# A change to a kernel

A Trainium2 kernel in raw Bass for eight cores. Each change is traced through the code before it is run; then its result is given, and at the end why.

## The inputs

From the reference program:

~~~python
D_MODEL = 1024
BATCH = 16
SEQ = 256
DEPTH = 1
DEC_BATCH = 8
DEC_SEQ = 1024
PAST_LEN = 512
GRID_W = 64
N_DIFF_HEADS = 6
DIFF_HEAD_DIM = 64
DIFF_V_DIM = 2 * DIFF_HEAD_DIM
N_FOURIER_HEADS = 4
FOURIER_HEAD_DIM = 64
D_FOURIER = N_FOURIER_HEADS * FOURIER_HEAD_DIM
D_ATTN = N_DIFF_HEADS * DIFF_V_DIM
D_MIX = D_FOURIER + D_ATTN
D_QK = N_DIFF_HEADS * 2 * DIFF_HEAD_DIM
D_IN = D_FOURIER + 2 * D_QK + D_ATTN
D_FF = 2816
CONV_W = 3
ROPE_THETA = 10000.0
EPS = 1e-6
Q_BLOCK = 128
def setup_inputs(seed: int = 0) -> dict:
    key = jax.random.key(seed)
    ks = jax.random.split(key, 26)
    f32 = jnp.float32
    def nrm(k, shape, s):
        return jax.random.normal(k, shape, f32) * s
    return {
        'x_prompt': nrm(ks[0], (BATCH, SEQ, D_MODEL), 1.0),
        'x_sample': nrm(ks[1], (DEC_BATCH, DEC_SEQ, D_MODEL), 1.0),
        'cache_k': nrm(ks[2], (DEC_BATCH, DEPTH, N_DIFF_HEADS, PAST_LEN, 2, DIFF_HEAD_DIM), 1.0),
        'cache_v': nrm(ks[3], (DEC_BATCH, DEPTH, N_DIFF_HEADS, PAST_LEN, DIFF_V_DIM), 1.0),
        'c': nrm(ks[4], (DEC_BATCH, D_MODEL), 1.0),
        'c_ctx': nrm(ks[5], (D_MODEL,), 1.0),
        'norm1_g': 1.0 + nrm(ks[6], (DEPTH, D_MODEL), 0.02),
        'norm2_g': 1.0 + nrm(ks[7], (DEPTH, D_MODEL), 0.02),
        'w_ada': nrm(ks[8], (DEPTH, D_MODEL, 6 * D_MODEL), 0.5 * D_MODEL ** -0.5),
        'b_ada': nrm(ks[9], (DEPTH, 6 * D_MODEL), 0.02),
        'w_in': nrm(ks[10], (DEPTH, D_MODEL, D_IN), D_MODEL ** -0.5),
        'q_norm_g': 1.0 + nrm(ks[11], (DEPTH, DIFF_HEAD_DIM), 0.02),
        'k_norm_g': 1.0 + nrm(ks[12], (DEPTH, DIFF_HEAD_DIM), 0.02),
        'lam_q1': nrm(ks[13], (DEPTH, DIFF_HEAD_DIM), 0.1),
        'lam_k1': nrm(ks[14], (DEPTH, DIFF_HEAD_DIM), 0.1),
        'lam_q2': nrm(ks[15], (DEPTH, DIFF_HEAD_DIM), 0.1),
        'lam_k2': nrm(ks[16], (DEPTH, DIFF_HEAD_DIM), 0.1),
        'subln_g': 1.0 + nrm(ks[17], (DEPTH, DIFF_V_DIM), 0.02),
        'w_out': nrm(ks[18], (DEPTH, D_MIX, D_MODEL), D_MIX ** -0.5),
        'w_gate': nrm(ks[19], (DEPTH, D_MODEL, D_FF), D_MODEL ** -0.5),
        'w_up': nrm(ks[20], (DEPTH, D_MODEL, D_FF), D_MODEL ** -0.5),
        'conv_w': nrm(ks[21], (DEPTH, CONV_W, D_FF), CONV_W ** -0.5),
        'conv_b': nrm(ks[22], (DEPTH, D_FF), 0.02),
        'w_down': nrm(ks[23], (DEPTH, D_FF, D_MODEL), D_FF ** -0.5),
    }
~~~

## The kernel

This version passes the check below. Parts that the changes do not touch are left out, as marked.

~~~python
import numpy as np
import ml_dtypes
import concourse.bass as bass
import concourse.mybir as mybir
from concourse.bass_utils import run_bass_kernel_spmd
from contextlib import ExitStack
F32 = mybir.dt.float32
BF16 = mybir.dt.bfloat16
AF = mybir.ActivationFunctionType
ALU = mybir.AluOpType
D = 1024
H = 6
DFF = 2816
NFC = DFF // 128
EPS = 1e-6
LAM_INIT = 0.8 - 0.6 * 1.0
# ... lines 17 to 19 left out
V_BADA, V_N1, V_N2, V_CS, V_CC, V_CW, V_CB, V_QG, V_KG, V_SG = 0, 48, 56, 64, 72, 80, 146, 168, 169, 170
def build_nc():
    nc = bass.Bass("TRN2", target_bir_lowering=False)
    def din(name, shape, dt=F32):
        return nc.dram_tensor(name, list(shape), dt, kind="ExternalInput").ap()
    def dout(name, shape, dt=F32):
        return nc.dram_tensor(name, list(shape), dt, kind="ExternalOutput").ap()
    xT = din("xT", [128, 3, 8, 512])
    ck = din("ck", [128, H, 512])
# ... lines 29 to 34 stand in the diff
    w_gate = din("w_gate", [NFC, 128, 8, 128])
    w_up = din("w_up", [NFC, 128, 8, 128])
    w_down = din("w_down", [8, 128, NFC, 128])
    c_bf = din("c_bf", [128, 4, 128], BF16)
    c_rope = din("c_rope", [128, 2, 1024])
    c_dftc = din("c_dftc", [128, 1026], BF16)
    c_dfts = din("c_dfts", [128, 4, 1024], BF16)
    c_dftp = din("c_dftp", [128, 2, 512], BF16)
    yT = dout("yT", [128, 3, 8, 512])
    nkT = dout("nkT", [128, H, 512])
    nv = dout("nv", [2, H, 256, 128])
    es = ExitStack()
    with es:
        def sb(name, shape, dt=F32):
            return es.enter_context(nc.sbuf_tensor(name, list(shape), dt))
        def sem(name):
            return es.enter_context(nc.semaphore(name))
        ps_all = es.enter_context(nc.psum_tensor("ps_all", [128, 4096], F32))
        def bank(i, n=512, off=0):
            return ps_all[:, i * 512 + off: i * 512 + off + n]
        vec = sb("vec", [128, NV])
        cbf = sb("cbf", [128, 4, 128], BF16)
        blk64, ones_bf, ident, perm = cbf[:, 0, :], cbf[:, 1, :], cbf[:, 2, :], cbf[:, 3, :]
        mods = sb("mods", [128, 6, 8, 2])
        G1 = sb("G1", [128, 8, 2])
# ... lines 60 to 65 stand in the diff
        xh = sb("xh", [128, 2], BF16)[:]
        uh = sb("uh", [1, 256], BF16)[:]
        dftp = sb("dftp", [128, 2, 512], BF16)[:]
        R0 = 73728
        ARENA_BYTES = R0 + 131456
        arena = sb("arena", [128, ARENA_BYTES // 4])
        def carve(off, shape, dt=F32):
            n = 1
            for s_ in shape[1:]:
                n *= s_
# ... lines 76 to 83 left out
            elif len(shape) == 4:
# ... lines 85 to 88 left out
        mixT = hT
# ... lines 90 to 92 left out
        lamb = carve(R0 + 125216, [128, 256])
# ... lines 94 to 125 left out
        w_r = [carve(oS + i * 2048, [128, 4, 128]) for i in range(2)]
        oS += 2 * 2048
        on_r = [carve(oS + i * 1024, [128, 4, 128], BF16) for i in range(2)]
# ... lines 129 to 135 left out
        tsc = [carve(oS + i * 128 + 112, [128, 4]) for i in range(2)]
# ... lines 137 to 144 left out
        NX = 3
# ... lines 146 to 151 left out
        NGU = 6
        t1x_r = [carve(R0 + 42272 + i * 2048, [128, 512]) for i in range(3)]
        t1f = [carve(R0 + 67584 + i * 6144, [128, NTOK]) for i in range(2)]
        wg_r = [carve(R0 + 79872 + i * 4096, [128, 8, 128], BF16) for i in range(NGU)]
        wu_r = [carve(R0 + 79872 + i * 4096 + 2048, [128, 8, 128], BF16) for i in range(NGU)]
# ... lines 157 to 164 stand in the diff
        d_win = [sem("d_win%d" % i) for i in range(5)]
        d_win0b, d_win1b = sem("d_win0b"), sem("d_win1b")
        d_xr = [sem("d_xr%d" % i) for i in range(3)]
        d_rope, d_dftc, d_dftp, d_dfts, d_vc, d_wout, d_ck = [
            sem("d_" + n) for n in ("rope", "dftc", "dftp", "dfts", "vc", "wout", "ck")]
        d_nk = [sem("d_nk%d" % i) for i in range(2)]
        d_nv = [sem("d_nv%d" % i) for i in range(2)]
        d_gux = [sem("d_gux%d" % i) for i in range(NX)]
        d_gu = [sem("d_gu%d" % i) for i in range(NGU)]
        d_wd = [sem("d_wd%d" % i) for i in range(8)]
        d_y = sem("d_y")
        s_eps, s_cexp, s_pre = sem("s_eps"), sem("s_cexp"), sem("s_pre")
        ada_mm, ada_ev, s_G = sem("ada_mm"), sem("ada_ev"), sem("s_G")
        sq1_ok, ss1_mm, ln1_ok, rs1_ok = sem("sq1_ok"), sem("ss1_mm"), sem("ln1_ok"), sem("rs1_ok")
        xn_ok, h_d, h_a = sem("xn_ok"), sem("h_d"), sem("h_a")
        pj_mm, xf_cp, sq_ok, ms_mm = sem("pj_mm"), sem("xf_cp"), sem("sq_ok"), sem("ms_mm")
        ln_ok, rs_ok, qn_ok, cast_ok = sem("ln_ok"), sem("rs_ok"), sem("qn_ok"), sem("cast_ok")
        rot_mm, t1_ok, t2_ok, qk_ok, kc_ok = sem("rot_mm"), sem("t1_ok"), sem("t2_ok"), sem("qk_ok"), sem("kc_ok")
        v_mm, v_eva, v_evd, v_cast = sem("v_mm"), sem("v_eva"), sem("v_evd"), sem("v_cast")
        xr_ok, xh_ok, uh_mm, uh_ok = sem("xr_ok"), sem("xh_ok"), sem("uh_mm"), sem("uh_ok")
        h_p = sem("h_p")
        fu_mm, fu_eva, fu_evd = sem("fu_mm"), sem("fu_eva"), sem("fu_evd")
        fs_mm, fs_b, fs_t, fs_ok = sem("fs_mm"), sem("fs_b"), sem("fs_t"), sem("fs_ok")
        f2_mm, f2_eva, f2_evd = sem("f2_mm"), sem("f2_eva"), sem("f2_evd")
        qk_mm, e_ok, av_mm, s_ones = sem("qk_mm"), sem("e_ok"), sem("av_mm"), sem("s_ones")
# ... lines 190 to 196 stand in the diff
        gx_mm, ux_mm, t1x_a, cvx_ok, six_ok, uTx_ok = (
            sem("gx_mm"), sem("ux_mm"), sem("t1x_a"), sem("cvx_ok"), sem("six_ok"), sem("uTx_ok"))
        g_mm, u_mm, t1_a, cv_ok = sem("g_mm"), sem("u_mm"), sem("t1_a"), sem("cv_ok")
        si_ok, uT_ok, dn_mm, y_ok = sem("si_ok"), sem("uT_ok"), sem("dn_mm"), sem("y_ok")
        n1_blocks = (2, 0, 1)
# ... lines 202 to 216 left out
        def kst_unit(hh):
            return order.index((8 + hh, 2))
# ... lines 219 to 237 left out
        groups = []
        for hh in range(H):
            groups.append(("s", hh, 0))
            groups.append(("p", hh, 1024))
        for hh in range(H):
            groups.append(("s", hh, 512))
        NG = len(groups)
        aun = []
        for gi, (kind, hh, q0) in enumerate(groups):
            nt = 12 if kind == "s" else 2
            for ti in range(nt):
                aun.append((gi, ti, ti == 0, ti == nt - 1))
# ... lines 250 to 252 left out
        end_step = [0] * NG
        u_next = 0
        while u_next < NA:
            t = len(av_at)
            here = []
            while u_next < NA and u_next <= t - 2 and len(here) < (2 if t - u_next > 2 else 1):
                gi, ti, first, last = aun[u_next]
                if first and gi > 0 and t < end_step[gi - 1] + 2:
                    break
                if last:
                    end_step[gi] = t
                here.append(u_next)
                u_next += 1
# ... lines 266 to 272 stand in the diff
        p_last = [g for g in range(NG) if groups[g][0] == "p"][-1]
# ... lines 274 to 307 stand in the diff
        u_p = max(u for u in range(NA) if groups[aun[u][0]][0] == "p")
        fin_order = sorted([(end_step[g] + 0.5, "ev", g) for g in range(NG)]
# ... lines 310 to 316 stand in the diff
                           + [(ss_parts[2] + 3.5 + 1.5 * k, "h2", k) for k in range(8)])
        pool_order = sorted([(end_step[g] + 2.5, "sq", g) for g in range(NG)]
                            + [(ada_step[n - 4] + 0.9, "wa", n) for n in range(4, 16)]
                            + [(ada_step[15] + 0.9, "wout", 0)]
                            + [(ada_step[15] + 2 + f, "gux", f) for f in range(NX)])
        def k_tile(g, ti, p_):
            kind, hh, q0 = groups[g]
            if kind == "p":
                return kT_p[:, hh, 256 * p_ + ti * 128: 256 * p_ + (ti + 1) * 128]
            if ti >= 8:
                return kT_cache[:, hh, (ti - 8) * 128:(ti - 7) * 128]
            return kT_s[:, hh, ti * 128:(ti + 1) * 128]
        def q_cols(g, c0, n):
            kind, hh, q0 = groups[g]
            if kind == "p":
                return qT_p[:, hh, c0:c0 + n]
            return qT_s[:, hh, q0 + c0:q0 + c0 + n]
        def v_tile(g, ti, qb):
            kind, hh, q0 = groups[g]
            if kind == "p":
                return V_own[:, 8 + 2 * (qb // 2) + ti, hh, 0:129]
# ... lines 338 to 369 left out
        def pe_program(h):
            def ada_part(j, slots, landed, bk):
                for qq in range(4):
                    h.wait_ge(landed[qq], 16)
                    for c2 in range(2):
                        c = 2 * qq + c2
                        for k in range(8):
                            ins = h.matmul(bank(bk, 2, 2 * c), slots[qq][:, k, c2 * 128:(c2 + 1) * 128], sT[:, k, :], start=(k == 0), stop=(k == 7))
                    ins.then_inc(ada_mm, 1)
            def sumsq1(i, q):
# ... lines 380 to 382 left out
                for k in (2 * q, 2 * q + 1):
                    ins = h.matmul(bank(ss1_bank(i)), ones_bf, sq1[:, k, :], start=(k == 0), stop=(k == 7))
                ins.then_inc(ss1_mm, 1)
            h.wait_ge(d_cbf, 16)
            h.wait_ge(s_pre, 3)
# ... lines 388 to 392 left out
            def project(u):
# ... lines 394 to 406 left out
                for k in range(8):
# ... lines 408 to 415 left out
                    ins = h.matmul(bank(pj_banks[u % 4]), win_slots[g][:, k, mc * 128:(mc + 1) * 128], hT[:, k, b * 512:(b + 1) * 512],
                                   start=(k == 0), stop=(k == 7))
                ins.then_inc(pj_mm, 1)
            def mean_square(u):
# ... lines 420 to 423 left out
                h.matmul(bank(3), blk64, sq_r[v % 2], start=True, stop=True).then_inc(ms_mm, 1)
            def rotate(u):
# ... lines 426 to 429 left out
                h.matmul(bank(5), perm, qnb_r[w % 2], start=True, stop=True).then_inc(rot_mm, 1)
            def fourier_halves():
# ... lines 432 to 436 left out
                for fc in range(2):
                    ins = h.matmul(ps_all[0:1, 6 * 512 + fc * 128:6 * 512 + fc * 128 + 128], xh[:, fc:fc + 1], dftc[:, 0:128], start=True, stop=True)
                ins.then_inc(uh_mm, 1)
            def fourier_channels(i):
# ... lines 441 to 449 left out
                for fc in range(2):
                    if i < 4:
                        h.matmul(bank(bk, 256, fc * 256), xe[:, fc, i * 128:(i + 1) * 128], dftc[:, 0:256], start=True, stop=False)
                        ins = h.matmul(bank(bk, 256, fc * 256), xr[:, fc, i * 128:(i + 1) * 128], dftc[:, 256:512], start=False, stop=True)
                    else:
                        ins = h.matmul(bank(bk, 256, fc * 256), xp[:, fc, (i - 4) * 128:(i - 3) * 128], dftc[:, 0:256], start=True, stop=True)
                ins.then_inc(fu_mm, 1)
# ... lines 457 to 471 left out
            def fourier_prompt(n):
# ... lines 473 to 482 left out
                for jl in range(2):
                    for cs in range(2):
                        ins = h.matmul(bank(6 + n % 2, 256), u_tok[:, 4 + 2 * p_ + jl, fc * 256 + cs * 128: fc * 256 + cs * 128 + 128],
                                       dftp[:, jl, cs * 256: cs * 256 + 256], start=(jl == 0 and cs == 0), stop=(jl == 1 and cs == 1))
                ins.then_inc(f2_mm, 1)
            def values(n):
# ... lines 489 to 507 left out
                for k in range(8):
                    ins = h.matmul(bank(7), hT[:, k, i * 128:(i + 1) * 128], win_slots[4][:, k, :], start=(k == 0), stop=(k == 7))
                ins.then_inc(v_mm, 1)
            for t in range(T_END):
                if t < NU:
                    project(t)
                if t >= NU and t in T_V:
                    values(T_V.index(t))
# ... lines 516 to 526 left out
                    fourier_channels(2 * (t - T_U) + 1)
                if t in T_POS:
                    fourier_positions(T_POS.index(t))
                if T_PR <= t < T_PR + 2:
                    fourier_prompt(2 * (t - T_PR))
# ... lines 532 to 541 stand in the diff
                    h.wait_ge(x1_ok, n + 1)
                if kind == "ss":
                    h.wait_ge(ln2_ok, n + 1)
            def ada_quarter(n):
                bank7_free(("ada", n))
                h.wait_ge(d_wa1[n % 4], 16 * (n // 4 + 1))
                for c2 in range(2):
                    for k in range(8):
                        ins = h.matmul(bank(7, 2, 2 * c2), wa1[n % 4][:, k, c2 * 128:(c2 + 1) * 128], sT[:, k, :], start=(k == 0), stop=(k == 7))
                ins.then_inc(ada_mm, 1)
            def out_proj(j, part):
# ... lines 553 to 559 stand in the diff
                if part == 2:
                    ins.then_inc(op_mm, 1)
            def sumsq2_all(part):
                if part == 0:
                    bank7_free(("ss", 0))
                    h.wait_ge(sq2_ok, 8)
                for k in ((0, 1, 2), (3, 4, 5), (6, 7))[part]:
# ... lines 567 to 578 stand in the diff
                if t == 0:
                    h.wait_ge(qn_ok, qk_no[NU - 3] + 1)
                if t == 1:
                    h.wait_ge(qn_ok, qk_no[NU - 2] + 1)
                    h.wait_ge(ln_ok, 36)
                if t >= 2:
                    h.wait_ge(e_ok, t - 1)
                if first and groups[g][2] == 0:
                    h.wait_ge(qk_ok, rope_no[order.index((8 + groups[g][1], 1))] + 1)
                    h.wait_ge(d_ck, 16)
                if first and groups[g][0] == "p":
                    h.wait_ge(kc_ok, groups[g][1] + 1)
                halves = [(0, 0, 512)] if groups[g][0] == "s" else [(0, 0, 256), (1, 256, 256)]
                for p_, c0, n in halves:
# ... lines 593 to 595 left out
                    ins = h.matmul(bank(pr[1], n, c0), kt[64:128, :], q[64:128, :], start=True, stop=True)
                ins.then_inc(qk_mm, 1)
            def weighted_values(u):
                g, ti, first, last = aun[u]
                E = E_r[u % NE]
# ... lines 601 to 610 left out
                for r in range(8):
                    if first and g > 0 and r % 3 == 0:
                        h.wait_ge(o_ev, 3 * (g - 1) + r // 3 + 1)
                    qb = r % 4
                    ins = h.matmul(o_region(r), E[:, r // 4, qb * 128:(qb + 1) * 128], v_tile(g, ti, qb),
                                   start=first and r % 3 == 0, stop=last, skip_group_check=True)
                    if last and r in (2, 5):
                        ins.then_inc(o_mm, 1)
                ins.then_inc(av_mm, 1)
            def early_gate(f):
# ... lines 621 to 623 left out
                for k in range(8):
                    ins = h.matmul(bank(early_bank(f, 0)), wgx[f][:, k, :], hT[:, k, 1024:1536], start=(k == 0), stop=(k == 7))
                ins.then_inc(gx_mm, 1)
            def early_up(f):
                if f == 0:
                    h.wait_ge(x1_ok, 24)
                for k in range(8):
                    ins = h.matmul(bank(early_bank(f, 1)), wux[f][:, k, :], hT[:, k, 1024:1536], start=(k == 0), stop=(k == 7))
                ins.then_inc(ux_mm, 1)
            for t in range(ATT_STEPS):
                if t < NA:
                    scores(t)
# ... lines 636 to 643 stand in the diff
                    if t in op_parts[j]:
                        out_proj(j, op_parts[j].index(t))
                if t in ss_parts:
                    sumsq2_all(ss_parts.index(t))
            def sumsq2(i, m):
                h.wait_ge(sq2_ok, 8 * i + m + 1)
                h.matmul(bank((7, 3, 7)[i]), ones_bf, sq2[(8 * (i - 1) + m) % 3], start=(m == 0), stop=(m == 7)).then_inc(ss2_mm, 1)
            def out_proj_unit(i, m):
                b = blocks[i]
                if m >= 3:
                    h.wait_ge(x1_ok, 8 * i + m - 2)
                for k in range(8):
                    ins = h.matmul(bank(tail_bank(i, m)), wout[:, k, m * 128:(m + 1) * 128], mixed(k, b),
                                   start=(k == 0), stop=(k == 7))
# ... lines 658 to 671 stand in the diff
                    sumsq2(1, 6 + m)
            def gate_block(f, b):
                if f >= NX:
                    h.wait_ge(d_gu[(f - NX) % NGU], 32 * ((f - NX) // NGU + 1))
                if f == 1 and b == 0:
# ... lines 677 to 684 left out
                elif f >= 2:
                    h.wait_ge(uT_ok, done_g(f - 2) + (b + 2 if f - 2 >= NX else 2))
                for k in range(8):
# ... lines 688 to 692 left out
                    ins = h.matmul(bank(ffn_bank(f, b)), wg(f)[:, k, :], hT[:, k, b * 512:(b + 1) * 512], start=(k == 0), stop=(k == 7))
                ins.then_inc(g_mm, 1)
            def up_block(f, b):
# ... lines 696 to 701 left out
                for k in range(8):
                    ins = h.matmul(bank(ffn_bank(f, 3 + b)), wu(f)[:, k, :], hT[:, k, b * 512:(b + 1) * 512], start=(k == 0), stop=(k == 7))
                ins.then_inc(u_mm, 1)
# ... lines 705 to 724 left out
            for j in range(24):
                d_, b = j // 3, j % 3
                h.wait_ge(d_wd[d_], 16)
# ... lines 728 to 732 left out
                for f in range(NFC):
# ... lines 734 to 737 left out
                    ins = h.matmul(bank(down_bank(j)), wd[d_][:, f, :], uT[:, f, b * 512:(b + 1) * 512], start=(f == 0), stop=(f == NFC - 1))
                ins.then_inc(dn_mm, 1)
        def act_program(h):
            cond = vec[:, V_CS:V_CS + 16]
            h.wait_ge(d_vec, 16)
# ... lines 743 to 770 left out
            h.wait_ge(s_pre, 5)
            h.activation(out=lam_t[:, 2:4], in_=lam_t[:, 0:2], func=AF.Exp).then_inc(s_cexp, 1)
# ... lines 773 to 850 left out
            def early_linear(f):
                h.wait_ge(gx_mm, f + 1)
                h.activation(out=t1x(f), in_=bank(early_bank(f, 0)), func=AF.Identity,
                             scale=vec[:, V_CW + 22 + f:V_CW + 22 + f + 1], bias=vec[:, V_CB + f:V_CB + f + 1]).then_inc(t1x_a, 1)
# ... lines 855 to 868 left out
            for t in range(NA):
                E = E_r[t % NE]
# ... lines 871 to 923 left out
        def dve_program(h):
            cond = vec[:, V_CS:V_CS + 16]
            h.memset(epsc[:], EPS).then_inc(s_eps, 1)
            h.wait_ge(s_cexp, 1)
            h.tensor_scalar(out=tmp16[:, 1, :], in0=tmp16[:, 0, :], scalar1=1.0, scalar2=None, op0=ALU.add).then_inc(s_pre, 1)
            h.wait_ge(s_pre, 1)
            h.reciprocal(out=tmp16[:, 2, :], in_=tmp16[:, 1, :]).then_inc(s_pre, 1)
            h.wait_ge(s_pre, 2)
            h.tensor_tensor(out=sT[:].rearrange("p k c -> p c k"), in0=cond.rearrange("p (c k) -> p c k", c=2),
                            in1=tmp16[:, 2, :].rearrange("p (c k) -> p c k", c=2), op=ALU.mult).then_inc(s_pre, 1)
            h.wait_ge(s_pre, 3)
            h.wait_ge(d_lamb, 16)
            lv = lamb.rearrange("p (a c b) -> p a c b", a=2, c=2)
            h.tensor_tensor(out=lamjunk.rearrange("p (a b) -> p a b", a=2), in0=lv[:, :, 0, :], in1=lv[:, :, 1, :], op=ALU.mult).then_inc(s_pre, 1)
            h.wait_ge(s_pre, 4)
            h.tensor_reduce(out=lam_t[:, 0:2], in_=lamjunk.rearrange("p (a b) -> p a b", a=2), axis=mybir.AxisListType.X, op=ALU.add).then_inc(s_pre, 1)
            h.wait_ge(s_cexp, 2)
# ... lines 941 to 947 stand in the diff
                                in1=vec[:, V_BADA + j * 8:V_BADA + j * 8 + 8].unsqueeze(2).to_broadcast([128, 8, 2]), op=ALU.add).then_inc(ada_ev, 1)
            def scale_of(Gm, j, vcol, evicted):
                h.wait_ge(ada_ev, evicted)
                h.scalar_tensor_tensor(out=Gm[:], in0=mods[:, j, :, :], scalar=1.0, in1=vec[:, vcol:vcol + 8].unsqueeze(2).to_broadcast([128, 8, 2]),
                                       op0=ALU.add, op1=ALU.mult).then_inc(s_G, 1)
            def norm1(i, q0, q1):
                b = n1_blocks[i]
                if q0 == 0:
                    h.wait_ge(rs1_ok, i + 1)
                for q in range(q0, q1):
                    xq = x[b][:, 2 * q:2 * q + 2, :]
                    h.tensor_tensor(out=xq, in0=xq, in1=rstd1[i].unsqueeze(1).to_broadcast([128, 2, 512]), op=ALU.mult).then_inc(xn_ok, 1)
                    if i == 2:
                        h_on_dve(i, q)
            def h_on_dve(i, q):
                b = n1_blocks[i]
                cnd = 0 if b < 2 else 1
                for k in h_dve[i]:
                    if k // 2 == q:
                        h.wait_ge(xn_ok, 4 * i + q + 1)
                        h.tensor_scalar(out=hT[:, k, b * 512:(b + 1) * 512], in0=x[b][:, k, :], scalar1=G1[:, k, cnd:cnd + 1],
                                        scalar2=mods[:, 0, k, cnd:cnd + 1], op0=ALU.mult, op1=ALU.add).then_inc(h_d, 1)
# ... lines 970 to 982 left out
            def normalised(u):
# ... lines 984 to 1000 left out
                h.scalar_tensor_tensor(out=dst, in0=src_, scalar=gcol, in1=ln_r[v % 2], op0=ALU.mult, op1=ALU.mult).then_inc(qn_ok, 1)
            def roped(u):
# ... lines 1003 to 1010 left out
                h.tensor_tensor(out=t2_b, in0=bank(5), in1=sinT[:, b * 512:(b + 1) * 512], op=ALU.mult).then_inc(t2_ok, 1)
# ... lines 1012 to 1050 left out
            def evict(g):
                s_ = g % 2
# ... lines 1053 to 1062 left out
                h.reciprocal(out=rz[s_].unsqueeze(2), in_=o[:, :, 128:129]).then_inc(f_rz, 1)
            def combine(g):
                s_ = g % 2
                o = OS[s_]
                h.wait_ge(f_rz, g + 1)
                h.scalar_tensor_tensor(out=rho[s_].unsqueeze(2), in0=o[:, 0:4, 128:129], scalar=neglam, in1=rz[s_][:, 4:8].unsqueeze(2),
                                       op0=ALU.mult, op1=ALU.mult).then_inc(f_rho, 1)
                h.tensor_tensor(out=rsq[s_], in0=rz[s_][:, 0:4], in1=rz[s_][:, 0:4], op=ALU.mult).then_inc(f_rsq, 1)
                h.wait_ge(f_rho, g + 1)
                for qb in range(4):
                    h.scalar_tensor_tensor(out=w_r[s_][:, qb, :], in0=o[:, 4 + qb, 0:128], scalar=rho[s_][:, qb:qb + 1], in1=o[:, qb, 0:128],
                                           op0=ALU.mult, op1=ALU.add).then_inc(f_w, 1)
            def sum_of_squares(g):
                s_ = g % 2
                h.wait_ge(f_sq, g + 1)
                h.tensor_reduce(out=ssq[s_], in_=wsq[s_], axis=mybir.AxisListType.X, op=ALU.add).then_inc(f_ss, 1)
                h.wait_ge(f_ss, g + 1)
                h.wait_ge(f_rsq, g + 1)
                h.tensor_tensor(out=vv[s_], in0=ssq[s_], in1=rsq[s_], op=ALU.mult).then_inc(f_vv, 1)
            def scaled(g):
                s_ = g % 2
# ... lines 1084 to 1094 stand in the diff
                h.tensor_tensor(out=mods[:, j, c0:c0 + 2, :], in0=bank(7, 4).rearrange("p (c t) -> p c t", t=2),
                                in1=vec[:, V_BADA + j * 8 + c0:V_BADA + j * 8 + c0 + 2].unsqueeze(2).to_broadcast([128, 2, 2]), op=ALU.add).then_inc(ada_ev, 1)
            def residual(j, src_):
                b, m = blocks[j // 8], j % 8
                cnd = 0 if b < 2 else 1
# ... lines 1100 to 1104 left out
                h.scalar_tensor_tensor(out=x[b][:, m, :], in0=src_, scalar=mods[:, 2, m, cnd:cnd + 1], in1=x[b][:, m, :],
                                       op0=ALU.mult, op1=ALU.add).then_inc(x1_ok, 1)
            def norm2_chunk(i, k):
# ... lines 1108 to 1118 left out
                h.tensor_tensor(out=tmp, in0=x[b][:, k, :], in1=rstd2[i], op=ALU.mult).then_inc(xn2_ok, 1)
                if on_dve:
                    h.wait_ge(xn2_ok, 8 * i + k + 1)
                    h.tensor_scalar(out=hT[:, k, b * 512:(b + 1) * 512], in0=tmp, scalar1=G2[:, k, cnd:cnd + 1],
                                    scalar2=mods[:, 3, k, cnd:cnd + 1], op0=ALU.mult, op1=ALU.add).then_inc(h2_d, 1)
            def early_conv(f):
                gp = bank(early_bank(f, 0))
                w0 = vec[:, V_CW + f:V_CW + f + 1]
                w2 = vec[:, V_CW + 44 + f:V_CW + 44 + f + 1]
                h.wait_ge(t1x_a, f + 1)
                h.scalar_tensor_tensor(out=halves(t1x(f), 1, 256), in0=halves(gp, 0, 255), scalar=w0, in1=halves(t1x(f), 1, 256), op0=ALU.mult, op1=ALU.add).then_inc(cvx_ok, 1)
                h.wait_ge(cvx_ok, 2 * f + 1)
                h.scalar_tensor_tensor(out=halves(t1x(f), 0, 255), in0=halves(gp, 1, 256), scalar=w2, in1=halves(t1x(f), 0, 255), op0=ALU.mult, op1=ALU.add).then_inc(cvx_ok, 1)
            def early_product(f):
                h.wait_ge(six_ok, f + 1)
                h.wait_ge(ux_mm, f + 1)
                h.tensor_tensor(out=uT[:, f, 1024:1536], in0=t1x(f), in1=bank(early_bank(f, 1)), op=ALU.mult).then_inc(uTx_ok, 1)
            for key, what, g in fin_order:
                if what == "ev":
                    evict(g)
                elif what == "w":
                    combine(g)
                elif what == "ss":
# ... lines 1142 to 1149 stand in the diff
                    scale_of(G2, 4, V_N2, 18)
                elif what == "x1":
                    residual(g, bank(7))
                else:
                    norm2_chunk(0, g)
            for m in range(8):
                residual(8 + m, bank(tail_bank(1, m)))
                if m == 1:
# ... lines 1158 to 1165 stand in the diff
            for k in range(8):
                norm2_chunk(2, k)
            for f in range(NX):
                early_conv(f)
            for f in range(NX):
                early_product(f)
            for f in range(NFC):
                w0 = vec[:, V_CW + f:V_CW + f + 1]
                w2 = vec[:, V_CW + 44 + f:V_CW + 44 + f + 1]
# ... lines 1175 to 1179 left out
                h.scalar_tensor_tensor(out=t1[:, 1:1024], in0=gs[:, 0:1023], scalar=w0, in1=t1[:, 1:1024], op0=ALU.mult, op1=ALU.add).then_inc(cv_ok, 1)
                if f >= NX:
                    h.scalar_tensor_tensor(out=taps(t1, 1, 256), in0=gp[:, :, 0:255], scalar=w0, in1=taps(t1, 1, 256), op0=ALU.mult, op1=ALU.add).then_inc(cv_ok, 1)
                h.wait_ge(cv_ok, done_cv(f) + 1)
                h.scalar_tensor_tensor(out=t1[:, 0:1023], in0=gs[:, 1:1024], scalar=w2, in1=t1[:, 0:1023], op0=ALU.mult, op1=ALU.add).then_inc(cv_ok, 1)
                if f >= NX:
                    h.wait_ge(cv_ok, done_cv(f) + 2)
                    h.scalar_tensor_tensor(out=taps(t1, 0, 255), in0=gp[:, :, 1:256], scalar=w2, in1=taps(t1, 0, 255), op0=ALU.mult, op1=ALU.add).then_inc(cv_ok, 1)
                h.wait_ge(si_ok, f + 1)
                for b in range(nblk(f)):
                    h.wait_ge(u_mm, done_g(f) + b + 1)
                    h.tensor_tensor(out=uT[:, f, b * 512:(b + 1) * 512], in0=t1[:, b * 512:(b + 1) * 512], in1=bank(ffn_bank(f, 3 + b)), op=ALU.mult).then_inc(uT_ok, 1)
            for j in range(24):
                d_, b = j // 3, j % 3
                cnd = 0 if b < 2 else 1
                h.wait_ge(dn_mm, j + 1)
                h.scalar_tensor_tensor(out=x[b][:, d_, :], in0=bank(down_bank(j)), scalar=mods[:, 5, d_, cnd:cnd + 1], in1=x[b][:, d_, :],
                                       op0=ALU.mult, op1=ALU.add).then_inc(y_ok, 1)
        def pool_program(h):
# ... lines 1199 to 1218 left out
            def h_on_pool(i, q0, q1):
                b = n1_blocks[i]
                cnd = 0 if b < 2 else 1
                for k in h_pool[i]:
                    if q0 <= k // 2 < q1:
                        h.wait_ge(xn_ok, 4 * i + k // 2 + 1)
                        h.tensor_scalar(out=hT[:, k, b * 512:(b + 1) * 512], in0=x[b][:, k, :], scalar1=G1[:, k, cnd:cnd + 1],
                                        scalar2=mods[:, 0, k, cnd:cnd + 1], op0=ALU.mult, op1=ALU.add).then_inc(h_p, 1)
            def reload_x(b):
                h.dma_start(out=x[b], in_=xT[:, b, :, :]).then_inc(d_xr[b], 16)
            def cast_and_cos(u):
# ... lines 1230 to 1232 left out
                if b < 2:
# ... lines 1234 to 1240 left out
                    h.tensor_tensor(out=t1_r[w % 2], in0=qn_r[w % 2], in1=cosT[:, b * 512:(b + 1) * 512], op=ALU.mult).then_inc(t1_ok, 1)
# ... lines 1242 to 1248 left out
            for t in range(T_END):
# ... lines 1250 to 1253 left out
                if t == 22:
                    h.wait_ge(xn_ok, 12)
                    h.wait_ge(s_pre, 5)
# ... lines 1257 to 1283 left out
            for key, what, n in pool_order:
                if what == "wa":
                    load_wa1(n)
                elif what == "wout":
# ... lines 1288 to 1290 left out
                elif what == "gux":
# ... lines 1292 to 1294 left out
                else:
                    h.wait_ge(f_w, 4 * n + 4)
                    h.tensor_tensor(out=wsq[n % 2], in0=w_r[n % 2], in1=w_r[n % 2], op=ALU.mult).then_inc(f_sq, 1)
            def load_gu(f):
                s_ = (f - NX) % NGU
                if f >= NX + NGU:
# ... lines 1301 to 1307 stand in the diff
            h.wait_ge(op_mm, 24)
            for d_ in range(4):
                h.dma_start(out=wd[d_], in_=w_down[d_]).then_inc(d_wd[d_], 16)
            for f in range(NX + NGU, NFC):
                load_gu(f)
            for d_, f in ((4, 17), (5, 18), (6, 20)):
                h.wait_ge(u_mm, done_g(f) + 3)
                h.dma_start(out=wd[d_], in_=w_down[d_]).then_inc(d_wd[d_], 16)
            h.wait_ge(dn_mm, 3)
            h.dma_start(out=wd[7], in_=w_down[7]).then_inc(d_wd[7], 16)
        def sp_program(h):
            h.dma_start(out=vec[:], in_=vecT).then_inc(d_vec, 16)
            h.dma_start(out=cbf[:], in_=c_bf).then_inc(d_cbf, 16)
# ... lines 1321 to 1326 stand in the diff
            h.wait_ge(xn_ok, 10)
            h.wait_ge(h_d, h_count(h_dve, 0, 7))
            h.wait_ge(h_a, h_count(h_act, 0, 7))
            h.dma_start(out=dfts, in_=c_dfts).then_inc(d_dfts, 16)
            def store_keys(hh):
                h.wait_ge(qn_ok, qk_no[kst_unit(hh)] + 1)
                h.dma_start(out=nkT[:, hh, :], in_=kst_r[hh % 2]).then_inc(d_nk[hh % 2], 16)
# ... lines 1334 to 1339 left out
            store_values(0)
            store_values(1)
            store_keys(0)
            store_keys(1)
            store_values(2)
# ... lines 1345 to 1350 stand in the diff
                h.dma_start(out=yT[:, b, d_, :], in_=x[b][:, d_, :]).then_inc(d_y, 16)
            h.wait_ge(d_nk[0], 48)
            h.wait_ge(d_nk[1], 48)
            h.wait_ge(d_nv[0], 32)
            h.wait_ge(d_nv[1], 32)
# ... lines 1356 to 1360 left out
        dve_program(nc.vector)
    return nc
def _consts():
    bf = ml_dtypes.bfloat16
    blk = np.zeros((128, 128), np.float32)
    blk[:64, :64] = 1.0 / 64
    blk[64:, 64:] = 1.0 / 64
    ones = np.full((128, 128), 1.0 / D, np.float32)
    ident = np.eye(128, dtype=np.float32)
    p = np.arange(128)
    d = p % 64
    j = d % 32
    partner = p - j + (j + 16) % 32
    perm = np.zeros((128, 128), np.float32)
    perm[partner, p] = 1.0
    cbf = np.stack([blk, ones, ident, perm], 1).astype(bf)
    t = np.arange(1024)
    row = (t // 64).astype(np.float64)
    col = (t % 64).astype(np.float64)
    inv = 10000.0 ** (-np.arange(16) / 16.0)
    half = d // 32
    f = j % 16
    mem = j // 16
    pos = np.where(half[:, None] == 0, row[None, :], col[None, :])
# ... lines 1385 to 1387 left out
    rope = np.stack([cosT, sinT], 1).astype(np.float32)
# ... lines 1389 to 1391 left out
    for hh in range(2):
        C[hh * 64:(hh + 1) * 64, hh * 64:(hh + 1) * 64] = np.cos(a)
        Sn[hh * 64:(hh + 1) * 64, hh * 64:(hh + 1) * 64] = np.sin(a)
    alt = np.where(np.arange(512) % 2 == 0, 1.0, -1.0) / 256.0
    rows = np.concatenate([np.tile(alt, (128, 1)), alt[:128, None], np.zeros((128, 1))], 1)
    dftc = np.concatenate([C, Sn, C, -Sn, rows], 1).astype(bf)
# ... lines 1398 to 1400 left out
    dfts = half.reshape(4, 128, 1024).transpose(1, 0, 2).astype(bf)
    def posdft(n):
# ... lines 1403 to 1406 left out
        return m.reshape(n // 128, 128, 2 * n).transpose(1, 0, 2).astype(bf)
    return dict(c_bf=cbf, c_rope=rope, c_dftc=dftc, c_dfts=dfts, c_dftp=posdft(256))
_CACHE = {}
def _in_maps(inp):
    f = lambda a: np.ascontiguousarray(np.asarray(a, dtype=np.float32))
    cs = _consts()
    shared = dict(cs)
    def chunks(w, cols):
        w = np.asarray(w, np.float32)
        return np.ascontiguousarray(w.reshape(w.shape[0] // 128, 128, w.shape[1] // cols, cols).transpose(2, 1, 0, 3))
    shared["w_ada"] = chunks(inp["w_ada"][0], 256)
    shared["w_in"] = chunks(inp["w_in"][0], 512)
    shared["w_out"] = chunks(inp["w_out"][0], D)[0]
# ... lines 1420 to 1425 stand in the diff
    maps = []
    for i in range(NCORES):
        vt = np.zeros((128, NV), np.float32)
        vt[:, V_BADA:V_BADA + 48] = col(inp["b_ada"][0], 48)
        vt[:, V_N1:V_N1 + 8] = col(inp["norm1_g"][0], 8)
        vt[:, V_N2:V_N2 + 8] = col(inp["norm2_g"][0], 8)
        vt[:, V_CS:V_CS + 8] = col(inp["c"][i], 8)
        vt[:, V_CC:V_CC + 8] = col(inp["c_ctx"], 8)
        vt[:, V_CW:V_CW + 66] = col(np.asarray(inp["conv_w"][0]).reshape(-1), 66)
        vt[:, V_CB:V_CB + 22] = col(inp["conv_b"][0], 22)
        vt[:, V_QG] = np.tile(np.asarray(inp["q_norm_g"][0], np.float32), 2)
        vt[:, V_KG] = np.tile(np.asarray(inp["k_norm_g"][0], np.float32), 2)
        vt[:, V_SG] = np.asarray(inp["subln_g"][0], np.float32)
        m = dict(shared)
        m["vecT"] = vt
        x = np.concatenate([inp["x_sample"][i], inp["x_prompt"][2 * i], inp["x_prompt"][2 * i + 1]], 0)
        m["xT"] = f(np.asarray(x).reshape(3, 512, 8, 128).transpose(3, 0, 2, 1))
        m["ck"] = f(np.asarray(inp["cache_k"][i, 0]).reshape(H, 512, 128).transpose(2, 0, 1))
        m["cv"] = f(np.asarray(inp["cache_v"][i, 0]).reshape(H, 4, 128, 128).transpose(2, 1, 0, 3).reshape(128, 4, 768))
        maps.append(m)
    return maps
def kernel(**inp):
# ... lines 1448 to 1459 left out
~~~

## The check

Each version is built for the chip and then run in the instruction-level simulator with its race detector on. The run must end, and the outputs must be finite and agree with the reference within bounds. A version can fail by a data race, a semaphore race, a deadlock, NaN or inf, wrong values, a read of memory that it has not written, or a refusal by the build. The simulator fills memory that was never written with NaN and refuses most reads of bytes that still belong to an earlier tile.

## Change 1, to the kernel above

~~~diff
--- before.py
+++ after.py
@@ -29,6 +29,7 @@
     cv = din("cv", [128, 4, 768])
     vecT = din("vecT", [128, NV])
     lamv = din("lamv", [1, 256])
+    sgv = din("sgv", [1, 128])
     w_ada = din("w_ada", [24, 128, 8, 256])
     w_in = din("w_in", [5, 128, 8, 512])
     w_out = din("w_out", [128, 8, D])
@@ -60,6 +61,7 @@
         G2 = sb("G2", [128, 8, 2])
         sT = sb("sT", [128, 8, 2], BF16)
         lam_t = sb("lam_t", [128, 8])
+        sgr = sb("sgr", [128, 128])
         epsc = sb("epsc", [128, 1])
         tmp16 = sb("tmp16", [128, 3, 16])
         dftc = sb("dftc", [128, 1026], BF16)[:]
@@ -157,8 +159,7 @@
         wd_off = [104448, 110080, 115712, 121344, 79872 + 4096, 79872 + 9728, 79872 + 15360, 104448]
         wd = [carve(R0 + o_, [128, NFC, 128], BF16) for o_ in wd_off]
         neglam = lam_t[:, 5:6]
-        sgs = lam_t[:, 6:7]
-        d_vec, d_cbf, d_lamb = [sem("d_" + n) for n in ("vec", "cbf", "lamb")]
+        d_vec, d_cbf, d_lamb, d_sg = [sem("d_" + n) for n in ("vec", "cbf", "lamb", "sg")]
         d_x = [[sem("d_x%d_%d" % (i, q)) for q in range(4)] for i in range(3)]
         d_wa0 = [sem("d_wa0_%d" % i) for i in range(8)]
         d_wa1 = [sem("d_wa1_%d" % i) for i in range(4)]
@@ -190,7 +191,8 @@
         o_mm, o_ev = sem("o_mm"), sem("o_ev")
         f_rz, f_rho, f_rsq, f_w, f_sq = sem("f_rz"), sem("f_rho"), sem("f_rsq"), sem("f_w"), sem("f_sq")
         f_ss, f_vv, f_ln, f_rs, f_t = sem("f_ss"), sem("f_vv"), sem("f_ln"), sem("f_rs"), sem("f_t")
-        f_on, f_tr, f_ok = sem("f_on"), sem("f_tr"), sem("f_ok")
+        f_on, sg_ok = sem("f_on"), sem("sg_ok")
+        f_ok = [sem("f_ok%d" % i) for i in range(2)]
         op_mm, x1_ok, sq2_ok, ss2_mm = sem("op_mm"), sem("x1_ok"), sem("sq2_ok"), sem("ss2_mm")
         ln2_ok, rs2_ok = sem("ln2_ok"), sem("rs2_ok")
         xn2_ok, h2_d, h2_a = sem("xn2_ok"), sem("h2_d"), sem("h2_a")
@@ -266,7 +268,7 @@
             assert u_next >= min(t, NA) - NE + 2
             av_at.append(here)
         NSTEP = len(av_at)
-        LN_AFTER, TR_AFTER = 8, 11
+        LN_AFTER, MIX_AFTER = 8, 15
         ln_at = [min(end_step[g] + LN_AFTER, NA - 1) for g in range(NG)]
         no_av = [t for t in range(3, NSTEP) if len(av_at[t]) == 0]
         two_av = [t for t in range(3, NSTEP) if len(av_at[t]) == 2]
@@ -274,34 +276,19 @@
         q0_last = [g for g in range(NG) if groups[g][2] == 0][-1]
         ada_step = sorted(no_av[:9] + ln_at[:2] + ln_at[2:9:2] + [ln_at[7]])[:16]
         assert len(set(ada_step)) == 16
-        taken = list(ada_step)
-        tr_step = [0] * NG
-        for g in range(p_last + 1):
-            t = end_step[g] + TR_AFTER
-            while t in two_av or any(abs(t - u) < 2 for u in taken):
-                t += 1
-            tr_step[g] = t
-            taken.append(t)
         op_parts = []
-        g, t = p_last + 1, tr_step[p_last] + 2
-        while g < NG - 1 or len(op_parts) < 9:
+        t = end_step[p_last] + MIX_AFTER
+        while len(op_parts) < 9:
             if t in two_av:
                 t += 1
-            elif g < NG - 1 and t >= end_step[g] + TR_AFTER:
-                tr_step[g] = t
-                g, t = g + 1, t + 2
-            elif len(op_parts) < 9:
+            else:
                 parts = [u for u in range(t, t + 5) if u not in two_av][:3]
                 op_parts.append(parts)
                 t = parts[2] + (4 if len(op_parts) == 8 else 2)
-            else:
-                t += 1
         op_parts, ss_parts = op_parts[:8], op_parts[8]
         b7_users = [u for t_, u in sorted(
-            [(ada_step[n], ("ada", n)) for n in range(16)] + [(tr_step[g], ("tr", g)) for g in range(NG - 1)]
+            [(ada_step[n], ("ada", n)) for n in range(16)]
             + [(op_parts[j][0], ("op", j)) for j in range(8)] + [(ss_parts[0], ("ss", 0))])]
-        tr_step[NG - 1] = -1
-        b7_users.append(("tr", NG - 1))
         b7_before = {b7_users[i]: b7_users[i - 1] for i in range(1, len(b7_users))}
         ATT_STEPS = max(NSTEP, t + 1)
         blocks = (2, 0, 1)
@@ -310,7 +297,6 @@
                            + [(end_step[g] + 0.6, "w", g) for g in range(NG)]
                            + [(end_step[g] + 5.7, "ss", g) for g in range(NG - 1)]
                            + [(end_step[g] + LN_AFTER + 1.5, "on", g) for g in range(NG - 1)]
-                           + [(tr_step[g] + 0.5, "mix", g) for g in range(NG - 1)]
                            + [(ada_step[n] + 0.5, "ada", n) for n in range(16)]
                            + [(ada_step[15] + 0.6, "g2", 0)]
                            + [(op_parts[j][2] + 0.5, "x1", j) for j in range(8)]
@@ -532,10 +518,12 @@
                     fourier_prompt(2 * (t - T_PR) + 1)
                 if t < NU and t in T_V:
                     values(T_V.index(t))
+            def mixed_ready(g):
+                h.wait_ge(f_ok[0], 16 * (g // 2 + 1))
+                if g > 0:
+                    h.wait_ge(f_ok[1], 16 * ((g + 1) // 2))
             def bank7_free(user):
                 kind, n = b7_before.get(user, ("none", 0))
-                if kind == "tr":
-                    h.wait_ge(f_ok, n + 1)
                 if kind == "ada":
                     h.wait_ge(ada_ev, 2 + n + 1)
                 if kind == "op":
@@ -553,7 +541,7 @@
                 b, m = 2, j
                 if part == 0:
                     bank7_free(("op", j))
-                    h.wait_ge(f_ok, p_last + 1)
+                    mixed_ready(p_last)
                     h.wait_ge(d_wout, 16)
                 for k in ((0, 1, 2), (3, 4, 5), (6, 7))[part]:
                     ins = h.matmul(bank(7), wout[:, k, m * 128:(m + 1) * 128], mixed(k, b), start=(k == 0), stop=(k == 7))
@@ -567,12 +555,6 @@
                     ins = h.matmul(bank(7), ones_bf, sq2e[k], start=(k == 0), stop=(k == 7))
                 if part == 2:
                     ins.then_inc(ss2_mm, 1)
-            def transposes(g):
-                h.wait_ge(f_on, g + 1)
-                bank7_free(("tr", g))
-                for qb in range(4):
-                    ins = h.matmul(bank(7, 128, qb * 128), on_r[g % 2][:, qb, :], ident, start=True, stop=True)
-                ins.then_inc(f_tr, 1)
             def scores(t):
                 g, ti, first, last = aun[t]
                 pr = pairs[t % 2]
@@ -636,8 +618,6 @@
                 if t < NSTEP:
                     for u in av_at[t]:
                         weighted_values(u)
-                if t in tr_step:
-                    transposes(tr_step.index(t))
                 if t in ada_step:
                     ada_quarter(ada_step.index(t))
                 for j in range(8):
@@ -658,14 +638,12 @@
                 ins.then_inc(op_mm, 1)
                 if m >= 2:
                     sumsq2(i, m - 2)
-            h.wait_ge(f_ok, q0_last + 1)
+            mixed_ready(q0_last)
             h.wait_ge(e_ok, NA)
             for m in range(8):
                 out_proj_unit(1, m)
-                if m == 5:
-                    transposes(NG - 1)
             h.wait_ge(o_ev, 3 * NG)
-            h.wait_ge(f_ok, NG)
+            mixed_ready(NG - 1)
             for m in range(8):
                 out_proj_unit(2, m)
                 if m < 2:
@@ -941,7 +919,8 @@
             h.tensor_tensor(out=lam_t[:, 4:5], in0=lam_t[:, 2:3], in1=lam_t[:, 3:4], op=ALU.subtract).then_inc(s_pre, 1)
             h.wait_ge(s_pre, 6)
             h.tensor_scalar(out=lam_t[:, 5:6], in0=lam_t[:, 4:5], scalar1=LAM_INIT, scalar2=-1.0, op0=ALU.add, op1=ALU.mult).then_inc(s_pre, 1)
-            h.tensor_scalar(out=lam_t[:, 6:7], in0=vec[:, V_SG:V_SG + 1], scalar1=1.0 - LAM_INIT, scalar2=None, op0=ALU.mult).then_inc(s_pre, 1)
+            h.wait_ge(d_sg, 16)
+            h.tensor_scalar(out=sgr[:], in0=sgr[:], scalar1=1.0 - LAM_INIT, scalar2=None, op0=ALU.mult).then_inc(sg_ok, 1)
             def ada_mods(g, j):
                 h.wait_ge(ada_mm, 4 * g + 4)
                 h.tensor_tensor(out=mods[:, j, :, :], in0=bank(6 + g, 16).rearrange("p (c t) -> p c t", t=2),
@@ -1084,11 +1063,13 @@
                 h.wait_ge(f_rs, g + 1)
                 h.tensor_tensor(out=tsc[s_], in0=rs[s_], in1=rz[s_][:, 0:4], op=ALU.mult).then_inc(f_t, 1)
                 h.wait_ge(f_t, g + 1)
-                h.tensor_tensor(out=on_r[s_], in0=w_r[s_], in1=tsc[s_].unsqueeze(2).to_broadcast([128, 4, 128]), op=ALU.mult).then_inc(f_on, 1)
-            def to_mix(g):
-                kind, hh, q0 = groups[g]
-                h.wait_ge(f_tr, g + 1)
-                h.tensor_scalar(out=mixT[:, 2 + hh, q0:q0 + 512], in0=bank(7), scalar1=sgs, scalar2=None, op0=ALU.mult).then_inc(f_ok, 1)
+                if g == 0:
+                    h.wait_ge(sg_ok, 1)
+                if g >= 2:
+                    h.wait_ge(f_ok[s_], 16 * (g // 2))
+                for qb in range(4):
+                    h.scalar_tensor_tensor(out=on_r[s_][:, qb, :], in0=w_r[s_][:, qb, :], scalar=tsc[s_][:, qb:qb + 1], in1=sgr[:],
+                                           op0=ALU.mult, op1=ALU.mult).then_inc(f_on, 1)
             def ada_quarter_mods(n):
                 j, c0 = 2 + n // 4, 2 * (n % 4)
                 h.wait_ge(ada_mm, 8 + n + 1)
@@ -1142,8 +1123,6 @@
                     sum_of_squares(g)
                 elif what == "on":
                     scaled(g)
-                elif what == "mix":
-                    to_mix(g)
                 elif what == "ada":
                     ada_quarter_mods(g)
                 elif what == "g2":
@@ -1158,8 +1137,6 @@
                     sum_of_squares(NG - 1)
                 if m == 3:
                     scaled(NG - 1)
-                if m == 5:
-                    to_mix(NG - 1)
             for m in range(8):
                 residual(16 + m, bank(tail_bank(2, m)))
                 norm2_chunk(1, m)
@@ -1301,7 +1278,8 @@
                     h.wait_ge(u_mm, done_g(f - NGU) + 3)
                 h.dma_start(out=wg_r[s_], in_=w_gate[f]).then_inc(d_gu[s_], 16)
                 h.dma_start(out=wu_r[s_], in_=w_up[f]).then_inc(d_gu[s_], 16)
-            h.wait_ge(f_ok, NG)
+            h.wait_ge(f_ok[0], 16 * (NG // 2))
+            h.wait_ge(f_ok[1], 16 * (NG // 2))
             h.wait_ge(h2_d, 8)
             for f in range(NX, NX + NGU):
                 load_gu(f)
@@ -1321,6 +1299,7 @@
             for q in range(4):
                 h.dma_start(out=x[2][:, 2 * q:2 * q + 2, :], in_=xT[:, 2, 2 * q:2 * q + 2, :]).then_inc(d_x[2][q], 16)
             h.dma_start(out=lamb, in_=lamv.partition_broadcast(128)).then_inc(d_lamb, 16)
+            h.dma_start(out=sgr[:], in_=sgv.partition_broadcast(128)).then_inc(d_sg, 16)
             h.wait_ge(ada_mm, 8)
             h.dma_start(out=dftc, in_=c_dftc).then_inc(d_dftc, 16)
             h.dma_start(out=dftp, in_=c_dftp).then_inc(d_dftp, 16)
@@ -1345,6 +1324,15 @@
             store_values(3)
             for hh in range(2, H):
                 store_keys(hh)
+            def transpose_rows(g):
+                kind, hh, q0 = groups[g]
+                h.wait_ge(f_on, 4 * g + 4)
+                if g >= 2:
+                    h.wait_ge(f_ok[g % 2], 16 * (g // 2))
+                h.dma_start_transpose(out=mixT[:, 2 + hh, q0:q0 + 512].rearrange("p (a b) -> p a b", a=4),
+                                      in_=on_r[g % 2].rearrange("p a b -> p (a b)")).then_inc(f_ok[g % 2], 16)
+            for g in range(NG):
+                transpose_rows(g)
             for j in range(24):
                 d_, b = j // 3, j % 3
                 h.wait_ge(y_ok, j + 1)
@@ -1420,6 +1408,7 @@
     shared["w_gate"] = chunks(inp["w_gate"][0], 128)
     shared["w_up"] = chunks(inp["w_up"][0], 128)
     shared["w_down"] = chunks(inp["w_down"][0], 128)
+    shared["sgv"] = f(inp["subln_g"][0]).reshape(1, 128)
     shared["lamv"] = f(np.concatenate([inp["lam_q1"][0], inp["lam_k1"][0], inp["lam_q2"][0], inp["lam_k2"][0]])).reshape(1, 256)
     def col(v, n):
         return np.asarray(v, np.float32).reshape(n, 128).T
~~~

### Trace

1. Hunks in order.
 - `sgv` input [1,128]; `sgr` SBUF [128,128] fp32, 512 bytes per partition.
 - `sgs` goes; `d_sg` is added. `f_tr` goes, `sg_ok` arrives, and `f_ok` becomes two semaphores.
 - Schedule: `tr_step` and the `tr` users of bank 7 go; `op_parts` starts at `end_step[p_last] + 15`.
 - PE: `mixed_ready`; `transposes` removed.
 - DVE: `sgs` becomes an in-place scaling of `sgr`; `scaled` makes four `f_on` increments per group; `to_mix` is removed.
 - Pool: the wait before `load_gu`. SP: load of `sgr`, and `transpose_rows` for each group. Host: `sgv`.

2. Space. Named tensors with NV = 171 (`V_SG` = 170 is the last column shown; NV is left out): 684 vec, 1024 cbf, 384 mods, 64+64 G1/G2, 32 sT, 32 lam_t, 512 sgr, 4 epsc, 192 tmp16, 2052 dftc, 4 xh, 512 uh, 2048 dftp, and the arena 73728+131456 = 205184. The sum is 212792 bytes. The Trainium skill's SBUF page gives 224−16 = about 208 KiB, 212992 bytes. That leaves 200 bytes. Padding to 32 bytes would add 20 (vec), 28 (epsc), 28 (dftc), 28 (xh), giving 212896, which still fits. Padding to 64 would not. The padding rule of raw allocation is not stated, so this is tight but fits on the numbers shown.

3. Who writes `sgr` before its first read? SP issues `dma_start(out=sgr[:], in_=sgv.partition_broadcast(128)).then_inc(d_sg, 16)` before its `wait_ge(ada_mm, 8)`, so no cycle holds it back. DVE waits `d_sg, 16`, multiplies by 0.8 in place, and increments `sg_ok`; `scaled(0)` waits `sg_ok, 1`. The form matches `lamb` from [1,256]. Closed.

4. `s_pre` now ends at 7, not 8: three increments for the sigmoid, 4 and 5 for the products, 6 for the difference, 7 for `neglam`. Does any wait ask for 8? Printed waits reach only 6. `combine` reads `neglam` after `wait_ge(f_rz, g + 1)`, and `f_rz` is raised by a later DVE instruction in a strict FIFO, so no wait for 8 is needed there. A wait in left-out lines cannot be judged.

5. Counts of `f_on`. Four `scalar_tensor_tensor` per group: group 0 gives 4, group 9 gives 40, group 17 gives 72. SP waits `4 * g + 4`: 4, 40, 72. All writes of a group precede its transpose. Operands: `w_r` fp32, a [128,1] fp32 column of `tsc`, `sgr` fp32, bf16 output in SBUF; all are legal on VectorE. `tsc` is covered by `f_t`.

6. Reuse of `on_r`. Could DVE overwrite a slot that a DMA still reads? `scaled(2)` waits `f_ok[0]` ≥ 16, the full count of transpose 0; `scaled(9)` waits `f_ok[1]` ≥ 64, which is transposes 1, 3, 5, 7; `scaled(17)` waits `f_ok[1]` ≥ 128, eight transposes through 15. Right.

7. Two DMAs on one semaphore? The DMA page warns that increments of transfers in flight can mix. Groups g and g+1 use different semaphores, and `transpose_rows(g)` waits `f_ok[g % 2]` ≥ 16·(g//2) before issuing. At g = 10 that is 80, five earlier even transfers. One transfer per semaphore is in flight at a time. The same page's corruption warning concerns two transposing streams; all these come from SP, one stream, and every printed DMA elsewhere is plain.

8. `mixed_ready`. NG = 18, `p_last` = 11, `q0_last` = 10. For 11: `f_ok[0]` ≥ 96 (0,2,..,10) and `f_ok[1]` ≥ 96 (1,..,11). For 10: 96 and 80. For 17: 144 and 144. The Pool wait is 144 and 144. Each covers exactly the groups wanted, and block 0 needs only the `s` groups up to 10.

9. Layout of the transpose. The old matmul with `ident` gave mixT[d, q0+128·qb+q] = on[q,qb,d]·sgs[d]. The new input is [128,512] with column 128·qb+d and partition q; the output is [128,4,128] over (d, qb, q). Block-wise transposition gives the same cells, and the factor now lies along d in the free dimension through `sgr`. bf16, 128 partitions, SBUF destination and HWDGE satisfy the DMA page. Its 32-byte alignment: slots step 1024 bytes, columns 1024 bytes; the base `oS` is left out.

10. Does the DMA overwrite `hT` (= `mixT`) while projections still read it? SP's `f_on` wait descends from `f_w`, `f_rz`, `evict` and PE's attention output, which PE issues after every `project` and `values`; matmuls complete in program order. Closed.

11. Bank 7. Removed users leave ada, op, ss; `bank7_free` waits for `ada_ev`, `x1_ok`, `ln2_ok` remain for the links between them. After `ss`, `transposes(15)` used to wait on `ln2_ok`. Next, `sumsq2(2, 0)` starts bank 7: is the reader of the `ss` sum done? PE first passes `mixed_ready(17)`, which needs `scaled(17)` on DVE, after every `norm2_chunk(0, k)` in `fin_order`; those need `rstd2[0]`, made from that sum. Ordered. `tail_bank` is left out.

12. Deadlock? `op_parts` starts 15 steps after group 11 ends. PE blocked there has already issued the scores up to that step, so ACT reaches `ln_at` = end+8, DVE's `on` item at end+9.5 precedes any `x1` item, and SP has only the early loads, stores of projection results and the earlier transposes ahead of the transpose. At the tail, `scaled(17)` at m == 3 follows units (1,0..3), which need only group 10. PE then waits for 17. The y stores come after the transposes on SP, and transposes never wait on them. No cycle.

13. `ada_step` against `op_parts`: the latest candidates come from `no_av[:9]` and `ln_at[8]`, all before end_step[11]+15, so no quarter falls inside an accumulation on bank 7. The first op needs `mixed_ready`, which now replaces the lost `tr` link.

14. Pool's `load_gu` loads over the attention arena wait for all 18 transposes, and `f_ok` follows the last read of `w_r`, `tsc` and `on_r`. Closed.

15. Weighing. No fault is certain. Remaining doubts are the 200 bytes of space and unseen `s_pre` or `f_on` waits. The riskiest new access is the DMA read of `on_r` against its rewriting, closed by `h.wait_ge(f_ok[s_], 16 * (g // 2))`. The forecast is a pass.

Verdict before the run: it passes the check (chance of passing: 77 in 100).

### Result

The version was refused by the build.

~~~text
AssertionError: ran out of SBUF while allocating tensor arena (dt.float32[128, 51296]); need 205184B, have 205120B (base=24224, top=229344)
  line 1438, in kernel: _CACHE["nc"] = build_nc()
  line 73, in build_nc: arena = sb("arena", [128, ARENA_BYTES // 4])
  line 50, in sb: return es.enter_context(nc.sbuf_tensor(name, list(shape), dt))
~~~

## Trying a fix

The allocator refuses `arena`: it needs 205184 bytes, and between base 24224 and top 229344 only 205120 remain, 64 too few. `ARENA_BYTES` is 73728 + 131456, unchanged; the base grew by the added `sgr = sb("sgr", [128, 128])`, 512 bytes per partition. Without it 448 bytes would be spare. A repair must free at least 64 bytes and keep `sgr`. `tmp16` holds 192 bytes. Its printed uses end when DVE writes `sT`, raising `s_pre` to 3. PE waits for that before its first matmul, and `mods[:, 2]` onward are written only by `ada_quarter_mods` after later `ada_mm` counts. `mods[:, 2:5]` has exactly three rows of 16 fp32 and can hold `tmp16`. Making `sgr` bf16 would also fit, but would round the gain.

~~~diff
--- before.py
+++ after.py
@@ -64,5 +64,5 @@
         sgr = sb("sgr", [128, 128])
         epsc = sb("epsc", [128, 1])
-        tmp16 = sb("tmp16", [128, 3, 16])
+        tmp16 = mods[:, 2:5, :, :].rearrange("p a b c -> p a (b c)")
         dftc = sb("dftc", [128, 1026], BF16)[:]
         xh = sb("xh", [128, 2], BF16)[:]
~~~

Removing 192 bytes from the base leaves `arena` 128 bytes to spare and moves it by a multiple of 64, so 32-byte alignment is kept. The preamble finishes with the shared rows before the modulation vectors are written there. The new risk is a use of `tmp16` in left-out lines after that point. The refusal may also have hidden a fault in the transposes or in an unseen wait on `s_pre`. A pass remains more likely. Chance of passing: 72 in 100.

The patched version passed the check.

The run confirms that the build now fits and the check passes; the patched version was not run on a chip. The patch cures the fault and keeps the change whole, though `tmp16` loses storage of its own. The try says that rows 2 onward are "written only by `ada_quarter_mods`"; `ada_mods(g, j)` takes its row as an argument and its calls are left out, so this rests on unseen lines. The order of the printed lines does not need it: both functions wait for an `ada_mm` count that PE raises only after `h.wait_ge(s_pre, 3)`, which follows the last printed read of `tmp16`. A use of `tmp16` in left-out lines cannot be judged. The 256-byte `ident` slice, without a printed reader now, is another place to mend.

## Why change 1 failed

All SBUF tensors allocated before `arena`, and the arena itself, must fit together between the allocator's base and top. The refusal message gives that rule; the sizes come from the code. Before the change the named tensors left a margin of 448 bytes, and the added `sgr` takes 512. Removing the transposes freed none of it, since the bank they used is PSUM, the size of the arena is fixed and `cbf` keeps its `ident` slice.

On a chip. The build refuses this version, so no program exists and nothing reaches a chip.

The trace in hindsight. Step 2 went wrong. It reached 212792 bytes, then 212896 after padding to 32, set them against 212992, and closed with "tight but fits on the numbers shown". Its sum of the named tensors is right for `NV` equal to 171: 7608 raw, 7712 padded. The assumption was that the whole 224−16 KiB belongs to these tensors, with nothing else reserved.

The message's top is 32 bytes below 229376. Its base less 16384 is 7840, which is 128 above 7712; no printed line names the source of that 128. A margin of 96 bytes was therefore no proof. The same step noted that 64-byte padding would not fit, and step 15 kept the doubt but still forecast a pass.

The printed code also held a remedy that the trace did not look for: the three fp32 rows of `tmp16` serve the preamble in the printed lines, while `mods` waits empty for its later rows.

Step 13 says every ada quarter precedes the projection parts, but never computes `no_av[:9]`. The passing run shows no fault there, yet the trace did not prove the claim.

To carry over. When a change adds an SBUF tensor ahead of an arena that nearly fills the partition, a margin of about a hundred bytes by hand is an open risk, because the builder's base and top can differ from the nominal 208 KiB. Check also for scratch tensors and constants whose last use comes before other storage is first written, or whose last reader the change removes.
